# Decoder layer: pooling and causal attention, cross-attention, gated feed-forward, norms

A Trainium2 kernel in Tile, and a series of changes to it. Each change is traced through the code, then its result is given.

`Stream` loads weight chunks on the sync queue into `raw` tiles and splits each into a rounded `hi` and a residual `lo`; `three` then forms a product from three TensorE matmuls that accumulate in PSUM. The layer runs a pooled and causally masked attention mix, a cross-attention on `mem` and a gated feed-forward, each closed by a `Norm`. Generators such as `do_v`, `do_u` and `do_xk` are advanced by `run` a few steps at a time, so projection matmuls are interleaved with scores, transposes and window sums. Large activations share nine 8 KiB slots of tag `a8`, and the eight PSUM banks are divided between the pools `pacc` and `pmisc`. Semaphores are generated from the tile accesses, and a slot is passed on once every access of its previous tile is over.

## The inputs

The reference program's inputs, by name, type and shape:

~~~text
x: float32 [1, 256, 1024]
mem: float32 [1, 256, 1024]
w_in: float32 [1, 1024, 2048]
w_pool: float32 [1, 4, 128, 128]
pool_scale: float32 [1, 512]
w_out: float32 [1, 1024, 1024]
ln1_g: float32 [1, 1024]
ln1_b: float32 [1, 1024]
w_xq: float32 [1, 1024, 1024]
w_xkv: float32 [1, 1024, 2048]
w_xo: float32 [1, 1024, 1024]
ln2_g: float32 [1, 1024]
ln2_b: float32 [1, 1024]
w_gate: float32 [1, 1024, 2816]
w_up: float32 [1, 1024, 2816]
w_down: float32 [1, 2816, 1024]
ln3_g: float32 [1, 1024]
ln3_b: float32 [1, 1024]
~~~

## The kernel

This version passes the check below.

~~~python
from contextlib import ExitStack
import concourse.bass as bass
import concourse.tile as tile
from concourse import mybir
from concourse.masks import make_identity
from concourse._compat import with_exitstack
F32 = mybir.dt.float32
F32R = mybir.dt.float32r
AF = mybir.ActivationFunctionType
OP = mybir.AluOpType
AX = mybir.AxisListType
P = 128
D = 1024
S = 256
T = S // P
KD = D // P
CW = 256
HD = 64
XH = 4
DFF = 2816
FB = DFF // P
NFC = DFF // CW
WINDOWS = (2, 4, 8, 16)
PADW = 16
ALPHA = 2.0 ** 0.25
EPS = 1e-5
NEG = -3.0e38
RAW_BUFS, W_BUFS, AHEAD = 5, 8, 6
A8_BUFS = 9
PR_BUFS = 6
def r32(t):
    return t.bitcast(F32)
class Stream:
    def __init__(self, nc, pool):
        self.nc, self.pool = nc, pool
        self.src, self.tiles, self.notes = [], [], {}
        self.used = 0
    def add(self, src, parts=2):
        n = src.shape[1] // parts
        first = len(self.src)
        self.src += [src[:, i * n:(i + 1) * n, :] for i in range(parts)]
        return range(first, len(self.src))
    def before(self, number, load):
        self.notes.setdefault(number, []).append(load)
    def prepare(self, upto):
        nc = self.nc
        while len(self.tiles) < min(upto, len(self.src)):
            i = len(self.tiles)
            for load in self.notes.pop(i, []):
                load()
            src = self.src[i]
            raw = self.pool.tile(list(src.shape), F32, tag="raw", name=f"w{i}r", bufs=RAW_BUFS)
            nc.sync.dma_start(raw, src)
            hi = self.pool.tile(list(src.shape), F32R, tag="hi", name=f"w{i}h")
            lo = self.pool.tile(list(src.shape), F32R, tag="lo", name=f"w{i}l")
            nc.scalar.copy(hi, raw)
            nc.vector.tensor_sub(lo, raw, r32(hi))
            self.tiles.append((hi, lo))
    def get(self, numbers, k):
        n = self.src[numbers[0]].shape[1]
        self.prepare(numbers[k // n] + 1)
        hi, lo = self.tiles[numbers[k // n]]
        return hi[:, k % n, :], lo[:, k % n, :]
    def done(self, numbers, k):
        n = self.src[numbers[0]].shape[1]
        if k % n == n - 1:
            self.used += 1
            self.prepare(self.used + AHEAD)
@with_exitstack
def decoder_layer(
    ctx: ExitStack, tc: tile.TileContext, x, mem, w_in, w_pool, pool_scale, w_out,
    ln1_g, ln1_b, w_xq, w_xkv, w_xo, ln2_g, ln2_b, w_gate, w_up, w_down, ln3_g, ln3_b, out,
):
    nc = tc.nc
    cp = ctx.enter_context(tc.tile_pool(name="const", bufs=1))
    wp = ctx.enter_context(tc.tile_pool(name="weights", bufs=W_BUFS))
    ap = ctx.enter_context(tc.tile_pool(name="acts", bufs=A8_BUFS))
    sp = ctx.enter_context(tc.tile_pool(name="small", bufs=3))
    pa = ctx.enter_context(tc.tile_pool(name="pacc", bufs=4, space=bass.MemoryType.PSUM))
    pb = ctx.enter_context(tc.tile_pool(name="pmisc", bufs=4, space=bass.MemoryType.PSUM))
    ctx.enter_context(tc.manual_schedule())
    def a8(name, dt=F32):
        return ap.tile([P, KD, S], dt, tag="a8", name=name)
    def bank(name):
        return pb.tile([P, 512], F32, tag="b", name=name)
    def accbank(name):
        return pa.tile([P, 512], F32, tag="acc", name=name)
    ws = Stream(nc, wp)
    def cols(w, c0, parts=2):
        return ws.add(w[:, c0:c0 + CW].rearrange("(k p) n -> p k n", p=P), parts)
    def rows(w, k0, c0):
        return ws.add(w[k0 * P:(k0 + 2) * P, c0:c0 + D].rearrange("(k p) n -> p k n", p=P))
    c_q = [cols(w_in, 512, 4), cols(w_in, 768)]
    c_k = [cols(w_in, 1024 + c * CW) for c in range(2)]
    c_v = [cols(w_in, 1536 + c * CW) for c in range(2)]
    c_u = [cols(w_in, c * CW) for c in range(2)]
    c_xk = [cols(w_xkv, c * CW) for c in range(4)]
    c_mix = [rows(w_out, k, 0) for k in range(0, KD, 2)]
    c_xv = [rows(w_xkv, k, D) for k in range(0, KD, 2)]
    c_xq = [cols(w_xq, c * CW) for c in range(4)]
    c_xo = [rows(w_xo, k, 0) for k in range(0, KD, 2)]
    c_gu = [(cols(w_gate, c * CW), cols(w_up, c * CW)) for c in range(NFC)]
    c_dn = [rows(w_down, k, 0) for k in range(0, FB, 2)]
    xt = ap.tile([P, T, D], F32, tag="a8", name="xt")
    mt = ap.tile([P, T, D], F32, tag="a8", name="mt")
    def load_x(c):
        nc.sync.dma_start(xt[:, :, c * CW:(c + 1) * CW],
                          x[:, c * CW:(c + 1) * CW].rearrange("(t p) d -> p t d", p=P))
    def load_mem():
        nc.sync.dma_start(mt, mem.rearrange("(t p) d -> p t d", p=P))
    wpl = cp.tile([P, 4, P], F32, name="wpl")
    psc = cp.tile([P, 4], F32, name="psc")
    def load_pool():
        nc.sync.dma_start(wpl, w_pool.rearrange("g c d -> c g d"))
        with nc.allow_non_contiguous_dma(reason="512 scales"):
            nc.sync.dma_start(psc, pool_scale.rearrange("(g d) -> d g", g=4))
    gb = {}
    def load_gb(i, g, b):
        def load():
            gb[i] = []
            for v, tag in ((g, "g"), (b, "b")):
                t = cp.tile([P, D], F32, tag=tag, name=f"{tag}{i}")
                nc.sync.dma_start(t, v[None, :].to_broadcast([P, D]))
                gb[i].append(t)
        return load
    load_x(0)
    ws.before(c_q[0][1], lambda: load_x(1))
    ws.before(c_q[0][2], lambda: load_x(2))
    ws.before(c_q[0][3], lambda: load_x(3))
    ws.before(c_v[1][0], load_mem)
    ws.before(c_u[1][0], load_pool)
    ws.before(c_mix[0][0], load_gb(1, ln1_g, ln1_b))
    ws.before(c_xo[0][0], load_gb(2, ln2_g, ln2_b))
    ws.before(c_dn[2][0], load_gb(3, ln3_g, ln3_b))
    ident = cp.tile([P, P], F32, name="ident")
    make_identity(nc, ident)
    tri = cp.tile([P, S], F32, name="tri")
    nc.gpsimd.memset(tri, 0.0)
    nc.gpsimd.affine_select(
        out=tri[:, P:], in_=tri[:, P:], compare_op=OP.is_ge, fill=NEG, base=0,
        pattern=[[-1, P]], channel_multiplier=1,
    )
    cnt = cp.tile([P, PADW], F32, name="cnt")
    nc.gpsimd.iota(cnt, pattern=[[1, PADW]], base=1, channel_multiplier=0,
                   allow_small_or_imprecise_dtypes=True)
    mhalf = cp.tile([P, 1], F32, name="mhalf")
    nc.gpsimd.memset(mhalf, -0.5)
    upad = cp.tile([P, 4, PADW + S], F32, name="upad")
    nc.gpsimd.memset(upad[:, :, :PADW], 0.0)
    fac = cp.tile([P, 4, PADW], F32, name="fac")
    def three(ps, w, y, start, stop):
        (wa, wb), (ya, yb) = w, y
        nc.tensor.matmul(ps, wa, ya, start=start, stop=False)
        nc.tensor.matmul(ps, wa, yb, start=False, stop=False)
        nc.tensor.matmul(ps, wb, ya, start=False, stop=stop)
    def pair(hl, *ix):
        return hl[0][ix], hl[1][ix]
    ALL = slice(None)
    def proj_t(pss, numbers, yT, last=True):
        for f in range(2):
            for k in range(KD):
                hi, lo = ws.get(numbers, k)
                s = slice(f * P, (f + 1) * P)
                three(pss[f], (hi[:, s], lo[:, s]), pair(yT, ALL, k), k == 0, k == KD - 1)
                if f == 1 and last:
                    ws.done(numbers, k)
                yield
    def proj_n(ps, numbers, yT, t, last=True):
        for k in range(KD):
            three(ps, pair(yT, ALL, k, slice(t * P, (t + 1) * P)), ws.get(numbers, k), k == 0, k == KD - 1)
            if last:
                ws.done(numbers, k)
            yield
    def proj_rows(acc, chunks, get, ts, ns, first, last, free):
        nk = 2 * len(chunks)
        for c, (k0, numbers) in enumerate(chunks):
            for t in ts:
                for j in range(2):
                    i = 2 * c + j
                    y = pair(get(k0 + j), ALL, slice(t * P, (t + 1) * P))
                    hi, lo = ws.get(numbers, j)
                    for n in ns:
                        s = slice(n * 512, (n + 1) * 512)
                        three(acc[t][n], y, (hi[:, s], lo[:, s]), first and i == 0, last and i == nk - 1)
                    if free and t == ts[-1]:
                        ws.done(numbers, j)
                    yield
    def run(gen, n=None):
        while n is None or n > 0:
            if next(gen, gen) is gen:
                return False
            n = None if n is None else n - 1
        return True
    def split(h, l, ps, scale=None):
        nc.scalar.copy(h, ps)
        nc.vector.tensor_sub(l, ps, r32(h))
    def transpose_tok(dst, tok, t, k0):
        ps = bank("tp")
        for k in range(4):
            nc.tensor.transpose(ps[:, k * P:(k + 1) * P], tok[:, (k0 + k) * P:(k0 + k + 1) * P], ident)
        ts = slice(t * P, (t + 1) * P)
        split(dst[0][:, k0:k0 + 4, ts], dst[1][:, k0:k0 + 4, ts], ps.rearrange("p (k t) -> p k t", k=4))
    xT = (a8("xTh", F32R), a8("xTl", F32R))
    qkT = a8("qkT")
    qT, kT = qkT[:, 0:4, :], qkT[:, 4:8, :]
    pss = [accbank(f"pq{f}")[:, :S] for f in range(2)]
    for c in range(4):
        ws.prepare(c + 1)
        ps = bank("tx").rearrange("p (k t) -> p k t", k=2)
        for k in range(2):
            for t in range(T):
                nc.tensor.transpose(ps[:, k, t * P:(t + 1) * P],
                                    xt[:, t, (2 * c + k) * P:(2 * c + k + 1) * P], ident)
        split(xT[0][:, 2 * c:2 * c + 2, :], xT[1][:, 2 * c:2 * c + 2, :], ps)
        for k in range(2 * c, 2 * c + 2):
            hi, lo = ws.get(c_q[0], k)
            for f in range(2):
                s = slice(f * P, (f + 1) * P)
                three(pss[f], (hi[:, s], lo[:, s]), pair(xT, ALL, k), k == 0, k == KD - 1)
            ws.done(c_q[0], k)
    for f in range(2):
        nc.scalar.mul(qT[:, f, :], pss[f], HD ** -0.5)
    for dst, numbers, sc in ((qT[:, 2:4, :], c_q[1], HD ** -0.5), (kT[:, 0:2, :], c_k[0], 1.0),
                             (kT[:, 2:4, :], c_k[1], 1.0)):
        ps = accbank("pqk").rearrange("p (f t) -> p f t", f=2)
        run(proj_t([ps[:, f, :] for f in range(2)], numbers, xT))
        nc.scalar.mul(dst, ps, sc)
    for g, w in enumerate(WINDOWS):
        nc.vector.tensor_scalar(fac[:, g, :], cnt, float(w), 1.0 / w, op0=OP.min, op1=OP.mult)
    nc.vector.reciprocal(fac, fac)
    def exps(dst, src, mx):
        sm = sp.tile([P, 2], F32, name="sm", bufs=6)
        for j in range(2):
            nc.scalar.activation(dst[:, j, :], src[:, j, :], AF.Exp, bias=mx[:, j:j + 1], scale=1.0,
                                 accum_out=sm[:, j:j + 1])
        return sm
    def scaled(dst, sm):
        nc.vector.reciprocal(sm, sm)
        for j in range(2):
            nc.vector.tensor_scalar(dst[:, j, :], dst[:, j, :], sm[:, j:j + 1], None, op0=OP.mult)
    def negmax(src):
        mx = sp.tile([P, 2], F32, name="mx", bufs=6)
        nc.vector.tensor_reduce(mx, src, op=OP.max, axis=AX.X, negate=True)
        return mx
    probs = {}
    def scores(hq, t):
        w = (t + 1) * P
        pss = [bank(f"ps{j}").rearrange("p (h s) -> p h s", h=2) for j in range(2)]
        for h in range(2):
            for j in range(2):
                hs = slice(j * HD, (j + 1) * HD)
                hp = 2 * hq + h
                nc.tensor.matmul(pss[j][:, h, :w], qT[hs, hp, t * P:(t + 1) * P], kT[hs, hp, :w],
                                 start=True, stop=True)
        todo = []
        for j in range(2):
            pr = sp.tile([P, 2, S], F32, name="pr", bufs=PR_BUFS)[:, :, :w]
            nc.vector.tensor_add(pr, pss[j][:, :, :w], tri[:, None, S - w:].to_broadcast([P, 2, w]))
            mx = negmax(pr)
            todo.append((pr, exps(pr, pr, mx)))
            probs[hq, t, j] = pr
        for pr, sm in todo:
            scaled(pr, sm)
    cT = (a8("cTh", F32R), a8("cTl", F32R))
    pts = {}
    def probs_t(hp):
        p0 = bank("pt0").rearrange("p (j t) -> p j t", j=2)
        p1 = bank("pt1")[:, :S].rearrange("p (j t) -> p j t", j=2)
        for j in range(2):
            q0, q1 = probs[hp // 2, 0, j][:, hp % 2], probs[hp // 2, 1, j][:, hp % 2]
            nc.tensor.transpose(p0[:, j, :P], q0[:, :P], ident)
            nc.tensor.transpose(p0[:, j, P:], q1[:, :P], ident)
            nc.tensor.transpose(p1[:, j, :], q1[:, P:], ident)
        s0 = sp.tile([P, 2, S], F32, name="s0", bufs=2)
        s1 = sp.tile([P, 2, P], F32, name="s1", bufs=2)
        nc.vector.tensor_copy(s0, p0)
        nc.scalar.copy(s1, p1)
        pts[hp] = s0, s1
    vt = cp.tile([P, T, 512], F32, name="vt")
    def attend(hp):
        s0, s1 = pts[hp]
        po = bank("po")
        for j in range(2):
            hs = slice(j * HD, (j + 1) * HD)
            vs = slice((2 * hp + j) * HD, (2 * hp + j + 1) * HD)
            nc.tensor.matmul(po[hs, :S], vt[:, 0, vs], s0[:, j, :], start=True, stop=False)
            nc.tensor.matmul(po[hs, P:S], vt[:, 1, vs], s1[:, j, :], start=False, stop=True)
        split(cT[0][:, 4 + hp, :], cT[1][:, 4 + hp, :], po[:, :S])
    pooled = {}
    def windows(g):
        w = WINDOWS[g]
        cur, n = upad[:, g, :], 1
        while n < w:
            nxt = sp.tile([P, PADW + S], F32, name="win", bufs=3)
            nc.vector.tensor_add(nxt[:, 2 * n - 1:], cur[:, 2 * n - 1:], cur[:, n - 1:PADW + S - n])
            cur, n = nxt, 2 * n
        nc.vector.tensor_mul(cur[:, PADW:2 * PADW], cur[:, PADW:2 * PADW], fac[:, g, :])
        pl = upad[:, g, PADW:]
        nc.vector.scalar_tensor_tensor(pl, cur[:, PADW:], 1.0 / w, pl,
                                       op0=OP.mult, op1=OP.subtract)
        pooled[g] = pl
    def mix_pool(g):
        pm = bank("pm")
        nc.tensor.matmul(pm[:, :S], wpl[:, g, :], pooled[g], start=True, stop=True)
        nc.scalar.activation(cT[0][:, g, :], pm[:, :S], AF.Copy, bias=0.0, scale=psc[:, g:g + 1])
        nc.vector.scalar_tensor_tensor(cT[1][:, g, :], pm[:, :S], psc[:, g:g + 1],
                                       r32(cT[0][:, g, :]), op0=OP.mult, op1=OP.subtract)
    def do_v():
        for c in range(2):
            ps = accbank("pv").rearrange("p (t n) -> p t n", t=2)
            for t in range(T):
                yield from proj_n(ps[:, t, :], c_v[c], xT, t, t == T - 1)
            nc.scalar.copy(vt[:, :, c * CW:(c + 1) * CW], ps)
    def do_u():
        for c in range(2):
            ps = accbank("pu").rearrange("p (f t) -> p f t", f=2)
            yield from proj_t([ps[:, f, :] for f in range(2)], c_u[c], xT)
            nc.scalar.copy(upad[:, 2 * c:2 * c + 2, PADW:], ps)
            for f in range(2):
                windows(2 * c + f)
    mT = (a8("mTh", F32R), a8("mTl", F32R))
    xkT = a8("xkT")
    def do_xk():
        for c in range(4):
            ps = accbank("pxk").rearrange("p (f t) -> p f t", f=2)
            yield from proj_t([ps[:, f, :] for f in range(2)], c_xk[c], mT)
            nc.scalar.copy(xkT[:, 2 * c:2 * c + 2, :], ps)
    v, u, xk = do_v(), do_u(), do_xk()
    scores(0, 0)
    run(v, 4)
    scores(0, 1)
    run(v)
    probs_t(0)
    run(u, 4)
    probs_t(1)
    run(u, 4)
    scores(1, 0)
    attend(0)
    run(u, 4)
    scores(1, 1)
    attend(1)
    run(u)
    for t in range(T):
        transpose_tok(mT, mt[:, t, :], t, 0)
    for t in range(T):
        transpose_tok(mT, mt[:, t, :], t, 4)
    run(xk, 4)
    probs_t(2)
    mix_pool(0)
    run(xk, 6)
    probs_t(3)
    mix_pool(1)
    run(xk, 6)
    attend(2)
    run(xk, 6)
    attend(3)
    mix_pool(2)
    run(xk, 10)
    mix_pool(3)
    run(xk)
    class Norm:
        def __init__(self, i, tok, acc, dst=None):
            self.i, self.tok, self.acc = i, tok, acc
            self.r = sp.tile([P, D], F32, name="r", bufs=2)
            self.dst = self.r if dst is None else dst
            self.st = sp.tile([P, 2, 6], F32, name="st")
        def add(self, n):
            ns = slice(n * 512, (n + 1) * 512)
            nc.vector.scalar_tensor_tensor(self.r[:, ns], self.tok[:, ns], ALPHA, self.acc[n],
                                           op0=OP.mult, op1=OP.add)
            nc.vector.bn_stats(self.st[:, n, :], self.r[:, ns])
        def stats(self):
            self.mv = sp.tile([P, 2], F32, name="mv")
            nc.vector.bn_aggr(self.mv, self.st)
            self.rs = sp.tile([P, 1], F32, name="rs")
            nc.vector.tensor_scalar(self.rs, self.mv[:, 1:2], EPS, None, op0=OP.add)
            nc.gpsimd.tensor_tensor(self.rs, self.rs, mhalf, op=OP.pow)
        def scale(self, n):
            ns = slice(n * 512, (n + 1) * 512)
            g, b = gb[self.i]
            nc.vector.scalar_tensor_tensor(self.r[:, ns], self.r[:, ns], self.mv[:, 0:1], g[:, ns],
                                           op0=OP.subtract, op1=OP.mult)
            nc.vector.scalar_tensor_tensor(self.dst[:, ns], self.r[:, ns], self.rs, b[:, ns],
                                           op0=OP.mult, op1=OP.add)
    def project(chunks, get, held, norms):
        acc = [[accbank(f"acc{t}{n}") for n in range(2)] for t in range(T)]
        numbered = [(2 * i, c) for i, c in enumerate(chunks)]
        head, rest = numbered[:len(chunks) - held], numbered[len(chunks) - held:]
        if head:
            yield from proj_rows(acc, head, get, range(T), range(2), True, False, True)
        for t in range(T):
            norm = norms(t, acc[t])
            for n in range(2):
                yield from proj_rows(acc, rest, get, [t], [n], not head, True, t == T - 1 and n == 1)
                norm.add(n)
            norm.stats()
            yield norm
    def normed(gen):
        for got in gen:
            if got is not None:
                return got
    h1 = ap.tile([P, T, D], F32, tag="a8", name="h1")
    mix = project(c_mix, lambda k: (cT[0][:, k], cT[1][:, k]), 2,
                  lambda t, acc: Norm(1, xt[:, t, :], acc, h1[:, t, :]))
    n0 = normed(mix)
    for n in range(2):
        n0.scale(n)
    n1 = normed(mix)
    run(mix)
    for n in range(2):
        n1.scale(n)
    h1T = (a8("h1Th", F32R), a8("h1Tl", F32R))
    xv = ap.tile([P, T, D], F32, tag="a8", name="xv")
    def do_xv():
        acc = [[accbank(f"xv{t}{n}") for n in range(2)] for t in range(T)]
        yield from proj_rows(acc, [(2 * i, c) for i, c in enumerate(c_xv)], lambda k: (mT[0][:, k], mT[1][:, k]),
                             range(T), range(2), True, True, True)
        for t in range(T):
            for n in range(2):
                nc.scalar.copy(xv[:, t, n * 512:(n + 1) * 512], acc[t][n])
    gv = do_xv()
    run(gv, 8)
    for t in range(T):
        for k0 in (0, 4):
            transpose_tok(h1T, h1[:, t, :], t, k0)
            run(gv, 2)
    run(gv)
    xqT = a8("xqT")
    oT = (a8("oTh", F32R), a8("oTl", F32R))
    xpr, xpt = {}, {}
    def do_xq(h):
        ps = accbank("pxq").rearrange("p (f t) -> p f t", f=2)
        yield from proj_t([ps[:, f, :] for f in range(2)], c_xq[h], h1T)
        nc.scalar.mul(xqT[:, 2 * h:2 * h + 2, :], ps, 256 ** -0.5)
    def xscores(h):
        ps = bank("xs").rearrange("p (t s) -> p t s", t=2)
        for t in range(T):
            for kk in range(2):
                nc.tensor.matmul(ps[:, t, :], xqT[:, 2 * h + kk, t * P:(t + 1) * P], xkT[:, 2 * h + kk, :],
                                 start=kk == 0, stop=kk == 1)
        pr = sp.tile([P, 2, S], F32, name="xpr", tag="pr", bufs=PR_BUFS)
        scaled(pr, exps(pr, ps, negmax(ps)))
        xpr[h] = pr
    def xprobs_t(h):
        pp = bank("xpt").rearrange("p (s t) -> p s t", s=2)
        for s in range(2):
            for t in range(T):
                nc.tensor.transpose(pp[:, s, t * P:(t + 1) * P], xpr[h][:, t, s * P:(s + 1) * P], ident)
        st = sp.tile([P, 2, S], F32, name="xst", tag="s0", bufs=2)
        nc.vector.tensor_copy(st, pp)
        xpt[h] = st
    def xattend(h):
        po = bank("xo").rearrange("p (d t) -> p d t", d=2)
        for dd in range(2):
            for s in range(2):
                c = h * 256 + dd * P
                nc.tensor.matmul(po[:, dd, :], xv[:, s, c:c + P], xpt[h][:, s, :], start=s == 0, stop=s == 1)
        split(oT[0][:, 2 * h:2 * h + 2, :], oT[1][:, 2 * h:2 * h + 2, :], po)
    xq = [do_xq(h) for h in range(XH)]
    run(xq[0])
    run(xq[1], 4)
    xscores(0)
    run(xq[1])
    run(xq[2], 4)
    xscores(1)
    run(xq[2], 6)
    xprobs_t(0)
    run(xq[2])
    run(xq[3], 4)
    xscores(2)
    xattend(0)
    run(xq[3], 6)
    xprobs_t(1)
    run(xq[3])
    h2 = ap.tile([P, T, D], F32, tag="a8", name="h2")
    xo = project(c_xo, lambda k: (oT[0][:, k], oT[1][:, k]), 2,
                 lambda t, acc: Norm(2, h1[:, t, :], acc, h2[:, t, :]))
    xattend(1)
    xprobs_t(2)
    run(xo, 3)
    xscores(3)
    xattend(2)
    run(xo, 5)
    xprobs_t(3)
    xattend(3)
    h2T = (a8("h2Th", F32R), a8("h2Tl", F32R))
    gT = [(a8(f"gTh{i}", F32R), a8(f"gTl{i}", F32R)) for i in range(3)]
    n0 = normed(xo)
    for n in range(2):
        n0.scale(n)
    n1 = normed(xo)
    run(xo)
    for k0 in (0, 4):
        transpose_tok(h2T, h2[:, 0, :], 0, k0)
    def first_gu(t):
        ps = accbank("pgn")
        for i, numbers in enumerate(c_gu[0]):
            yield from proj_n(ps[:, i * CW:(i + 1) * CW], numbers, h2T, t, t == T - 1)
        sg = sp.tile([P, 512], F32, tag="pr", name="sg", bufs=PR_BUFS)[:, :CW]
        nc.scalar.activation(sg, ps[:, :CW], AF.Silu, bias=0.0, scale=1.0)
        nc.vector.tensor_mul(sg, sg, ps[:, CW:])
        yield sg
    def first_gu_t(t, sg):
        pt = bank("pgt")
        for f in range(2):
            nc.tensor.transpose(pt[:, f * P:(f + 1) * P], sg[:, f * P:(f + 1) * P], ident)
        ts = slice(t * P, (t + 1) * P)
        split(gT[0][0][:, 0:2, ts], gT[0][1][:, 0:2, ts], pt[:, :CW].rearrange("p (f t) -> p f t", f=2))
    for n in range(2):
        n1.scale(n)
    sg0 = normed(first_gu(0))
    for k0 in (0, 4):
        transpose_tok(h2T, h2[:, 1, :], 1, k0)
    gu1 = first_gu(1)
    run(gu1, 4)
    first_gu_t(0, sg0)
    sg1 = normed(gu1)
    for c in range(1, NFC):
        pg = accbank("pg").rearrange("p (f t) -> p f t", f=2)
        pu = bank("pu").rearrange("p (f t) -> p f t", f=2)
        run(proj_t([pg[:, f, :] for f in range(2)], c_gu[c][0], h2T))
        if c == 1:
            first_gu_t(1, sg1)
        run(proj_t([pu[:, f, :] for f in range(2)], c_gu[c][1], h2T))
        sg = sp.tile([P, 2, S], F32, name="sgt", tag="pr", bufs=PR_BUFS)
        nc.scalar.activation(sg, pg, AF.Silu, bias=0.0, scale=1.0)
        nc.vector.tensor_mul(sg, sg, pu)
        i, f = divmod(2 * c, KD)
        split(gT[i][0][:, f:f + 2, :], gT[i][1][:, f:f + 2, :], sg)
    dn = project(c_dn, lambda k: (gT[k // KD][0][:, k % KD], gT[k // KD][1][:, k % KD]), 3,
                 lambda t, acc: Norm(3, h2[:, t, :], acc))
    for t in range(T):
        norm = normed(dn)
        for n in range(2):
            norm.scale(n)
            nc.sync.dma_start(out[t * P:(t + 1) * P, n * 512:(n + 1) * 512], norm.r[:, n * 512:(n + 1) * 512])
    run(dn)
_INS = ["x", "mem", "w_in", "w_pool", "pool_scale", "w_out", "ln1_g", "ln1_b", "w_xq", "w_xkv", "w_xo",
        "ln2_g", "ln2_b", "w_gate", "w_up", "w_down", "ln3_g", "ln3_b"]
def kernel(**inputs):
    import numpy as np
    import concourse.bacc as bacc
    from concourse.bass_utils import run_bass_kernel_spmd
    nc = bacc.Bacc("TRN2", target_bir_lowering=False, num_devices=1)
    arrays, args = {}, []
    for name in _INS:
        a = np.ascontiguousarray(inputs[name])
        a = a.reshape(a.shape[1:])
        arrays[f"in_{name}"] = a
        args.append(nc.dram_tensor(f"in_{name}", a.shape, mybir.dt.from_np(a.dtype), kind="ExternalInput").ap())
    args.append(nc.dram_tensor("out_0", (S, D), F32, kind="ExternalOutput").ap())
    with tile.TileContext(nc) as tc:
        decoder_layer(tc, *args)
    r = run_bass_kernel_spmd(nc, [arrays], core_ids=[0])
    return r.results[0]["out_0"].reshape(1, S, D)
~~~

## The check

Each version is built for the chip and then run in the instruction-level simulator with its race detector on. The run must end, and the outputs must be finite and agree with the reference within bounds. A version can fail by a data race (a PSUM bank conflict among them), a semaphore race, a deadlock, NaN or inf, wrong values, a read of memory that it has not written, or a refusal by the build. The simulator fills memory that was never written with NaN and refuses most reads of bytes that still belong to an earlier tile. Tile gives a tile its slot at its first write; tiles of one tag take their slots in the order in which the code first writes them, while other ready work may be reordered; a deadlock over slots is found when the kernel is built.

## Change 1, to the kernel above

~~~diff
--- before.py
+++ after.py
@@ -34,7 +34,7 @@
     def __init__(self, nc, pool):
         self.nc, self.pool = nc, pool
         self.src, self.tiles, self.notes = [], [], {}
-        self.used = 0
+        self.used, self.ahead = 0, 0
     def add(self, src, parts=2):
         n = src.shape[1] // parts
         first = len(self.src)
@@ -127,7 +127,7 @@
     ws.before(c_q[0][1], lambda: load_x(1))
     ws.before(c_q[0][2], lambda: load_x(2))
     ws.before(c_q[0][3], lambda: load_x(3))
-    ws.before(c_v[1][0], load_mem)
+    ws.before(c_k[1][0], load_mem)
     ws.before(c_u[1][0], load_pool)
     ws.before(c_mix[0][0], load_gb(1, ln1_g, ln1_b))
     ws.before(c_xo[0][0], load_gb(2, ln2_g, ln2_b))
@@ -218,8 +218,10 @@
                 s = slice(f * P, (f + 1) * P)
                 three(pss[f], (hi[:, s], lo[:, s]), pair(xT, ALL, k), k == 0, k == KD - 1)
             ws.done(c_q[0], k)
+    ws.ahead = AHEAD
     for f in range(2):
         nc.scalar.mul(qT[:, f, :], pss[f], HD ** -0.5)
+    ws.prepare(ws.used + AHEAD)
     for dst, numbers, sc in ((qT[:, 2:4, :], c_q[1], HD ** -0.5), (kT[:, 0:2, :], c_k[0], 1.0),
                              (kT[:, 2:4, :], c_k[1], 1.0)):
         ps = accbank("pqk").rearrange("p (f t) -> p f t", f=2)
@@ -329,6 +331,8 @@
     scores(0, 0)
     run(v, 4)
     scores(0, 1)
+    run(v, 8)
+    transpose_tok(mT, mt[:, 0, :], 0, 0)
     run(v)
     probs_t(0)
     run(u, 4)
~~~

The change issues the `mem` load ahead of `c_k[1]`, adds an `ahead` field and a `ws.prepare` call, and transposes one part of `mt` into `mT` midway through `do_v`. Two things are to be checked: whether the load of `mt` precedes its first transpose, and whether the nine `a8` slots serve every live tile when `mT` is first written before `cT`.

Stream numbers 0 to 3 belong to `c_q[0]`, 4 and 5 to `c_q[1]`, 6 and 7 to `c_k[0]`, and 8 is `c_k[1][0]`, which now carries the note `load_mem`. `done` still adds `AHEAD`, so in iteration `c` = 2 of the first projection `used` becomes 3 and `prepare(9)` reaches number 8 and issues the DMA into `mt`. The added `ws.prepare(ws.used + AHEAD)` asks for 10 tiles, which `done` has already prepared. The first `transpose_tok` stands 12 steps into `do_v`, so the load precedes it in the code and the tracked write of `mt` makes it wait.

First writes of tag `a8` come in the order `xt`, `xTh`, `xTl`, `mt`, `qkT`, `mTh`, `mTl`, `cTh`, `cTl`: nine tiles for nine slots. The tenth, `xkT`, is written in `do_xk`, after `run(u)` has issued the last reads of `xTh` and `xTl`, so two slots come free without it.

The later loop repeats the part (0, 0) with the same data before `run(xk, 4)` reads `mT`.

Verdict: it passes the check.

Result: the version passed the check.

## Change 2, on top of change 1

~~~diff
--- before.py
+++ after.py
@@ -65,7 +65,7 @@
         n = self.src[numbers[0]].shape[1]
         if k % n == n - 1:
             self.used += 1
-            self.prepare(self.used + AHEAD)
+            self.prepare(self.used + self.ahead)
 @with_exitstack
 def decoder_layer(
     ctx: ExitStack, tc: tile.TileContext, x, mem, w_in, w_pool, pool_scale, w_out,
@@ -218,10 +218,8 @@
                 s = slice(f * P, (f + 1) * P)
                 three(pss[f], (hi[:, s], lo[:, s]), pair(xT, ALL, k), k == 0, k == KD - 1)
             ws.done(c_q[0], k)
-    ws.ahead = AHEAD
     for f in range(2):
         nc.scalar.mul(qT[:, f, :], pss[f], HD ** -0.5)
-    ws.prepare(ws.used + AHEAD)
     for dst, numbers, sc in ((qT[:, 2:4, :], c_q[1], HD ** -0.5), (kT[:, 0:2, :], c_k[0], 1.0),
                              (kT[:, 2:4, :], c_k[1], 1.0)):
         ps = accbank("pqk").rearrange("p (f t) -> p f t", f=2)
@@ -294,9 +292,9 @@
         cur, n = upad[:, g, :], 1
         while n < w:
             nxt = sp.tile([P, PADW + S], F32, name="win", bufs=3)
-            nc.vector.tensor_add(nxt[:, 2 * n - 1:], cur[:, 2 * n - 1:], cur[:, n - 1:PADW + S - n])
+            nc.gpsimd.tensor_add(nxt[:, 2 * n - 1:], cur[:, 2 * n - 1:], cur[:, n - 1:PADW + S - n])
             cur, n = nxt, 2 * n
-        nc.vector.tensor_mul(cur[:, PADW:2 * PADW], cur[:, PADW:2 * PADW], fac[:, g, :])
+        nc.gpsimd.tensor_mul(cur[:, PADW:2 * PADW], cur[:, PADW:2 * PADW], fac[:, g, :])
         pl = upad[:, g, PADW:]
         nc.vector.scalar_tensor_tensor(pl, cur[:, PADW:], 1.0 / w, pl,
                                        op0=OP.mult, op1=OP.subtract)
@@ -341,13 +339,15 @@
     scores(1, 0)
     attend(0)
     run(u, 4)
+    transpose_tok(mT, mt[:, 0, :], 0, 4)
+    run(u, 2)
     scores(1, 1)
     attend(1)
+    run(u, 6)
+    transpose_tok(mT, mt[:, 1, :], 1, 0)
+    run(u, 6)
+    transpose_tok(mT, mt[:, 1, :], 1, 4)
     run(u)
-    for t in range(T):
-        transpose_tok(mT, mt[:, t, :], t, 0)
-    for t in range(T):
-        transpose_tok(mT, mt[:, t, :], t, 4)
     run(xk, 4)
     probs_t(2)
     mix_pool(0)
~~~

The change makes `done` prepare by `self.ahead`, drops two lines after the first projection, moves window arithmetic to GpSimd, and spreads the `mT` transposes through `do_u`. Two things are to be checked: whether every weight tile and noted load is issued before its first reader under the value `ahead` holds, and whether the `transpose_tok` calls write all of `mT` before `do_xk` reads it.

With `ws.ahead = AHEAD` removed, `ahead` keeps the 0 from `__init__`, and `done` asks only for tiles that exist. `get` calls `self.prepare(numbers[k // n] + 1)` before it returns a tile, so the DMA, `copy` and `tensor_sub` precede each reader. Notes run in the same call. `load_x(0)` is called directly, and for `c` from 1 to 3 `ws.prepare(c + 1)` issues `load_x(c)` before the transposes of iteration `c`; the first `get` on `c_k[1]` issues `load_mem` before `do_v`; `c_u[1]` brings `load_pool` before `mix_pool(0)`. The three `load_gb` notes sit on chunks of each `project` head, ahead of its first `scale`. Every load is therefore in place.

`transpose_tok` writes four blocks by 128 tokens. Part (0, 0) follows 12 steps of `do_v`; (0, 4), (1, 0) and (1, 4) follow 12, 20 and 26 of the 32 steps of `do_u`. Together they fill 8 blocks by 256 tokens before `run(xk, 4)`. `mT` and `cT` complete nine `a8` tiles, and `xkT` follows the release of `xT`. The moved window operands all lie in SBUF.

Verdict: it passes the check.

Result: the version passed the check.

## Change 3, to the kernel above

~~~diff
--- before.py
+++ after.py
@@ -34,7 +34,7 @@
     def __init__(self, nc, pool):
         self.nc, self.pool = nc, pool
         self.src, self.tiles, self.notes = [], [], {}
-        self.used = 0
+        self.used, self.ahead = 0, 0
     def add(self, src, parts=2):
         n = src.shape[1] // parts
         first = len(self.src)
@@ -292,9 +292,9 @@
         cur, n = upad[:, g, :], 1
         while n < w:
             nxt = sp.tile([P, PADW + S], F32, name="win", bufs=3)
-            nc.vector.tensor_add(nxt[:, 2 * n - 1:], cur[:, 2 * n - 1:], cur[:, n - 1:PADW + S - n])
+            nc.gpsimd.tensor_add(nxt[:, 2 * n - 1:], cur[:, 2 * n - 1:], cur[:, n - 1:PADW + S - n])
             cur, n = nxt, 2 * n
-        nc.vector.tensor_mul(cur[:, PADW:2 * PADW], cur[:, PADW:2 * PADW], fac[:, g, :])
+        nc.gpsimd.tensor_mul(cur[:, PADW:2 * PADW], cur[:, PADW:2 * PADW], fac[:, g, :])
         pl = upad[:, g, PADW:]
         nc.vector.scalar_tensor_tensor(pl, cur[:, PADW:], 1.0 / w, pl,
                                        op0=OP.mult, op1=OP.subtract)
~~~

The change adds an `ahead` field to `Stream` and moves the additions and the `fac` multiplication in `windows` from VectorE to GpSimd. Two things are to be checked: whether every operand of the moved instructions is in SBUF and ordered against its writers and readers on other engines, and whether the three `win` slots are released in time for each `nxt`.

In `windows`, `cur` starts as `upad[:, g, :]` and then is a `win` tile, and `fac` belongs to pool `const`; all are SBUF tiles, which GpSimd can access. The PSUM result reaches `upad` by `nc.scalar.copy`, which precedes `windows` in `do_u`. `fac` is finished by `nc.vector.reciprocal` before the scores. These writes and the later `nc.vector.scalar_tensor_tensor`, which reads `cur` and overwrites `upad` in place, are tracked accesses, so semaphores order them across the engines. Both slices of an addition lie in the same partitions, so no GpSimd core reads what another GpSimd core wrote. The operands are legal and ordered.

The four windows 2, 4, 8 and 16 create 1, 2, 3 and 4 `win` tiles. When a `nxt` is first written, no earlier `win` tile other than `cur` is still to be read; the last one of the previous `g` ends with its `scalar_tensor_tensor`, which comes earlier in the code. Two of three slots therefore suffice.

The field `ahead` is not read by `done`, which still adds `AHEAD`.

Verdict: it passes the check.

Result: the version passed the check.

## Change 4, on top of change 2

~~~diff
--- before.py
+++ after.py
@@ -218,8 +218,10 @@
                 s = slice(f * P, (f + 1) * P)
                 three(pss[f], (hi[:, s], lo[:, s]), pair(xT, ALL, k), k == 0, k == KD - 1)
             ws.done(c_q[0], k)
+    ws.ahead = AHEAD
     for f in range(2):
         nc.scalar.mul(qT[:, f, :], pss[f], HD ** -0.5)
+    ws.prepare(ws.used + AHEAD)
     for dst, numbers, sc in ((qT[:, 2:4, :], c_q[1], HD ** -0.5), (kT[:, 0:2, :], c_k[0], 1.0),
                              (kT[:, 2:4, :], c_k[1], 1.0)):
         ps = accbank("pqk").rearrange("p (f t) -> p f t", f=2)
@@ -292,9 +294,9 @@
         cur, n = upad[:, g, :], 1
         while n < w:
             nxt = sp.tile([P, PADW + S], F32, name="win", bufs=3)
-            nc.gpsimd.tensor_add(nxt[:, 2 * n - 1:], cur[:, 2 * n - 1:], cur[:, n - 1:PADW + S - n])
+            nc.vector.tensor_add(nxt[:, 2 * n - 1:], cur[:, 2 * n - 1:], cur[:, n - 1:PADW + S - n])
             cur, n = nxt, 2 * n
-        nc.gpsimd.tensor_mul(cur[:, PADW:2 * PADW], cur[:, PADW:2 * PADW], fac[:, g, :])
+        nc.vector.tensor_mul(cur[:, PADW:2 * PADW], cur[:, PADW:2 * PADW], fac[:, g, :])
         pl = upad[:, g, PADW:]
         nc.vector.scalar_tensor_tensor(pl, cur[:, PADW:], 1.0 / w, pl,
                                        op0=OP.mult, op1=OP.subtract)
~~~

The change sets `ws.ahead` to `AHEAD` and calls `ws.prepare` after the first projection, and returns the arithmetic in `windows` to VectorE. Two things are to be checked: whether the `raw`, `hi` and `lo` slots can take all the tiles that `ws.prepare` requests there, and whether `mt` is given its `a8` slot and loaded before the first `transpose_tok` into `mT`.

During the first projection `ahead` is 0, so four tiles exist when `used` is 4. `ws.prepare(ws.used + AHEAD)` then requests numbers 4 to 9, six tiles. Each `raw` tile is read only by the `nc.scalar.copy` and `nc.vector.tensor_sub` issued right after its DMA, so the sixth finds a slot once the first one's pair is over, and five slots are enough. The matmuls on tiles 0 to 3 all precede the call, so six `hi` and six `lo` tiles stand against eight slots each. Later `done` calls keep at most `used` + 6 prepared.

Number 8 is one of the six, so `load_mem` is issued there. `xt`, `xTh`, `xTl` and, through the `nc.scalar.mul` loop just before, `qkT` hold four `a8` slots, and `mt` takes the fifth. `transpose_tok(mT, mt[:, 0, :], 0, 0)` follows 12 steps of `do_v`, after the load. `mT` takes slots six and seven, `cT` eight and nine.

All four parts of `mT` are still written before `run(xk, 4)`, and `windows` needs only two `win` slots.

Verdict: it passes the check.

Result: the version passed the check.

## Change 5, to the kernel above

~~~diff
--- before.py
+++ after.py
@@ -27,7 +27,7 @@
 NEG = -3.0e38
 RAW_BUFS, W_BUFS, AHEAD = 5, 8, 6
 A8_BUFS = 9
-PR_BUFS = 6
+PR_BUFS = 5
 def r32(t):
     return t.bitcast(F32)
 class Stream:
@@ -295,8 +295,8 @@
             nc.vector.tensor_add(nxt[:, 2 * n - 1:], cur[:, 2 * n - 1:], cur[:, n - 1:PADW + S - n])
             cur, n = nxt, 2 * n
         nc.vector.tensor_mul(cur[:, PADW:2 * PADW], cur[:, PADW:2 * PADW], fac[:, g, :])
-        pl = upad[:, g, PADW:]
-        nc.vector.scalar_tensor_tensor(pl, cur[:, PADW:], 1.0 / w, pl,
+        pl = sp.tile([P, S], F32, name="pl", bufs=4)
+        nc.vector.scalar_tensor_tensor(pl, cur[:, PADW:], 1.0 / w, upad[:, g, PADW:],
                                        op0=OP.mult, op1=OP.subtract)
         pooled[g] = pl
     def mix_pool(g):
~~~

The change lowers `PR_BUFS` to five and has `windows` write each pooled result to a new four-slot tile `pl` rather than in place in `upad`. Two things are to be checked: whether all pools together fit in the usable SBUF of a partition, and whether five `pr` slots hold every probability tile still awaiting `probs_t` or `xprobs_t`.

Slots are padded to 32 bytes per partition. Pool `const` holds `g`, `b` and `vt` at 4096 each, `upad` 4352, `wpl` 2048, `tri` 1024, `ident` 512, `fac` 256, `cnt` 64, and `psc` and `mhalf` at 32: 20608 bytes. `weights` takes 5 + 8 + 8 slots of 4096, or 86016, and `acts` nine of 8192, or 73728. The Trainium skill, page "SBUF — State Buffer", gives 224 KiB per partition less 16 KiB of DMA scratch, 212992 bytes. That leaves at most 32640 bytes for `small`.

`small` now needs 5 × 2048 for `pr`, 4 × 1024 for `pl`, 4096 for `s0`, 2048 for `s1`, 3 × 1088 for `win`, 2 × 4096 for `r`, and 768 for `sm`, `mx`, `st`, `mv` and `rs`: 32704 bytes. The pool does not fit.

`scores(0, 0)` and `scores(0, 1)` leave four `pr` tiles until `probs_t(1)`, and the `scores(1, ...)` calls four until `probs_t(3)`, so five slots would serve. The space for pool `small` decides.

Verdict: the build refuses it.

Result: the version was refused by the build.

~~~text
ValueError: Not enough space for pool "small" with 31.9375 kb per partition, max_allocated=0 in MemoryType.SB. There was 31.71875 kb per partition left
  Pool allocated at kernel.py:78
  line 553, in kernel: decoder_layer(tc, *args)
~~~

## Change 6, on top of change 2

~~~diff
--- before.py
+++ after.py
@@ -218,8 +218,10 @@
                 s = slice(f * P, (f + 1) * P)
                 three(pss[f], (hi[:, s], lo[:, s]), pair(xT, ALL, k), k == 0, k == KD - 1)
             ws.done(c_q[0], k)
+    ws.ahead = AHEAD
     for f in range(2):
         nc.scalar.mul(qT[:, f, :], pss[f], HD ** -0.5)
+    ws.prepare(ws.used + AHEAD)
     for dst, numbers, sc in ((qT[:, 2:4, :], c_q[1], HD ** -0.5), (kT[:, 0:2, :], c_k[0], 1.0),
                              (kT[:, 2:4, :], c_k[1], 1.0)):
         ps = accbank("pqk").rearrange("p (f t) -> p f t", f=2)
@@ -329,8 +331,6 @@
     scores(0, 0)
     run(v, 4)
     scores(0, 1)
-    run(v, 8)
-    transpose_tok(mT, mt[:, 0, :], 0, 0)
     run(v)
     probs_t(0)
     run(u, 4)
~~~

The change sets `ws.ahead` and calls `ws.prepare` after the first projection, and removes a `run(v, 8)` and the `transpose_tok` call after it. Two things are to be checked: whether the weight slots can take all the tiles that `ws.prepare` requests, and whether every part of `mT` that `do_xk` and `do_xv` read is written by a remaining `transpose_tok` call.

In the first projection `ahead` is 0, so four tiles exist when `ws.prepare(ws.used + AHEAD)` asks for ten. The six new ones pass through five `raw` slots, because each `raw` is read only by the `copy` and `tensor_sub` issued beside it. Six live `hi` and `lo` tiles stand against eight slots each, so the weight slots hold.

The remaining calls are `transpose_tok(mT, mt[:, 0, :], 0, 4)`, then (1, 0) and (1, 4). They write blocks 4 to 7 of tokens 0 to 127, and both halves of the blocks for tokens 128 to 255. Blocks 0 to 3 of tokens 0 to 127, a quarter of `mTh` and of `mTl`, get no write. When `mTh` is first written, `xt`, `xTh`, `xTl`, `qkT`, `mt`, `cTh` and `cTl` are all still live, so its slot has held no earlier tile.

`run(xk, 4)` starts with `k` = 0, and the first matmul of `three` reads `mTh[:, 0, :]`, all 256 columns, of which the first 128 were never written.

Verdict: it reads memory that it has not written, or goes out of bounds.

Result: the version read memory that it had not written, or went out of bounds.

~~~text
RuntimeError: Attempt to read data for sbuf tensor mTh_438 (id: 70) accessed memory that's partially uninitialized
~~~

## Change 7, to the kernel above

~~~diff
--- before.py
+++ after.py
@@ -295,8 +295,8 @@
             nc.vector.tensor_add(nxt[:, 2 * n - 1:], cur[:, 2 * n - 1:], cur[:, n - 1:PADW + S - n])
             cur, n = nxt, 2 * n
         nc.vector.tensor_mul(cur[:, PADW:2 * PADW], cur[:, PADW:2 * PADW], fac[:, g, :])
-        pl = upad[:, g, PADW:]
-        nc.vector.scalar_tensor_tensor(pl, cur[:, PADW:], 1.0 / w, pl,
+        pl = sp.tile([P, S], F32, name="pl", bufs=4)
+        nc.vector.scalar_tensor_tensor(pl, cur[:, PADW:], 1.0 / w, upad[:, g, PADW:],
                                        op0=OP.mult, op1=OP.subtract)
         pooled[g] = pl
     def mix_pool(g):
~~~

The change has `windows` write each pooled result to a new tile `pl` with four slots of its own rather than in place in `upad`. Two things are to be checked: whether each `pl` keeps its slot until `mix_pool` has read it, and whether all pools together, with the added tag, fit in the usable SBUF of a partition.

`windows` is called once for each of `g` = 0 to 3, and each call creates one `pl` under a tag of its own with `bufs=4`. Four tiles meet four slots, so none is handed on, and each `pl` stays intact until the matmul in `mix_pool(g)` reads `pooled[g]`. The slots of `pl` are enough.

Per partition, with slots padded to 32 bytes, `const` takes 20608 bytes, of which `g`, `b` and `vt` are 12288 and `upad` 4352. `weights` takes 21 slots of 4096, or 86016, and `acts` nine of 8192, or 73728. The Trainium skill, page "SBUF — State Buffer", states 224 KiB per partition less 16 KiB of DMA descriptor scratch, so 212992 bytes, which leaves at most 32640 for `small`.

That pool needs `pr` 6 × 2048, `r` 2 × 4096, `s0` 4096, `s1` 2048, `win` 3 × 1088, and 768 for `sm`, `mx`, `st`, `mv` and `rs`: 30656 bytes. The four new slots of 1024 raise it to 34752, which is at least 2112 bytes too many, so `small` cannot be placed.

Verdict: the build refuses it.

Result: the version was refused by the build.

~~~text
ValueError: Not enough space for pool "small" with 33.9375 kb per partition, max_allocated=0 in MemoryType.SB. There was 31.71875 kb per partition left
  Pool allocated at kernel.py:78
  line 553, in kernel: decoder_layer(tc, *args)
~~~

## Change 8, to the kernel above

~~~diff
--- before.py
+++ after.py
@@ -291,12 +291,12 @@
         w = WINDOWS[g]
         cur, n = upad[:, g, :], 1
         while n < w:
-            nxt = sp.tile([P, PADW + S], F32, name="win", bufs=3)
+            nxt = sp.tile([P, PADW + S], F32, name="win", bufs=4)
             nc.vector.tensor_add(nxt[:, 2 * n - 1:], cur[:, 2 * n - 1:], cur[:, n - 1:PADW + S - n])
             cur, n = nxt, 2 * n
         nc.vector.tensor_mul(cur[:, PADW:2 * PADW], cur[:, PADW:2 * PADW], fac[:, g, :])
-        pl = upad[:, g, PADW:]
-        nc.vector.scalar_tensor_tensor(pl, cur[:, PADW:], 1.0 / w, pl,
+        pl = sp.tile([P, S], F32, tag="win", name="pl", bufs=4)
+        nc.vector.scalar_tensor_tensor(pl, cur[:, PADW:], 1.0 / w, upad[:, g, PADW:],
                                        op0=OP.mult, op1=OP.subtract)
         pooled[g] = pl
     def mix_pool(g):
~~~

The change raises the `win` tag to four slots and has `windows` write each pooled result to a tile `pl` of that tag rather than in place in `upad`. Two things are to be checked: whether every `nxt` and `pl` can obtain a `win` slot while earlier `pl` tiles await `mix_pool`, and whether the enlarged tag still fits in SBUF.

`do_u` calls `windows` for all four `g` before `mix_pool(0)`, and each `pl` stays held until its `mix_pool`. In `windows(2)` two slots remain beside the `pl` tiles of `g` = 0 and 1; its three `nxt` alternate in them, and its own `pl` becomes the third one held. In `windows(3)` the first `nxt` takes the last slot. The second `nxt` reads that tile as `cur`, so all four slots are held: three `pl` and one `win`.

The `pl` of `g` = 0 is released by the matmul in `mix_pool(0)`. In TensorE's order that follows `run(xk, 4)`, whose matmuls read `mT[1]`, written by the `nc.vector.tensor_sub` of `split`. That subtraction comes after `windows(3)` on VectorE, whose written order `tc.manual_schedule()` keeps. The circle is closed. Later `lo` subtractions wait there too, so the five `raw` slots fill up.

The fourth `win` slot adds 1088 bytes, bringing all pools to 212096 of about 212800, which fits.

Verdict: it deadlocks.

Result: the version deadlocked.

~~~text
DeadlockException: Deadlock detected!
Tile w29r_1130 (needed by I-1131, InstDMACopy from kernel.py::53) is waiting for a slot of tag 'raw' of pool 'weights' (bufs=5); all of that tag's slots are held by w24r_962, w25r_980, w26r_1046, w27r_1064, w28r_1112.
Tile win_856 (needed by I-857, InstTensorTensor from kernel.py::295) is waiting for a slot of tag 'win' (without tag= or offset=, a tile's tag is its name) of pool 'small' (bufs=4); all of that tag's slots are held by pl_774, pl_781, pl_852, win_854.
If the tiles on a line above must be live at the same time, raise bufs= for their tag or give some of them another tag.
  line 552, in kernel: with tile.TileContext(nc) as tc:
~~~
